# A change to a kernel

A Trainium2 kernel in Tile. Each change is traced through the code before it is run; then its result is given, and at the end why.

## The inputs

From the reference program:

~~~python
D_MODEL = 1024
BATCH = 1
SEQ = 512
DEPTH = 2
NUM_META = 16
MIX_WIDTH = D_MODEL
ATTN_HEADS = D_MODEL // 256
QK_NOPE_DIM = 128
QK_ROPE_DIM = 64
V_HEAD_DIM = 128
Q_LORA_RANK = 3 * D_MODEL // 8
KV_LORA_RANK = D_MODEL // 4
ATTN_WIDTH = ATTN_HEADS * V_HEAD_DIM
ATTN_SCALE = 1.0 / math.sqrt(QK_NOPE_DIM + QK_ROPE_DIM)
ROPE_THETA = 10000.0
Q_BLOCK = 128
SSM_WIDTH = MIX_WIDTH - ATTN_WIDTH
SSM_GROUP = 16
SSM_GROUPS = SSM_WIDTH // SSM_GROUP
SSM_STATE = 64
SSM_CHUNK = 128
DT_MIN = 0.001
DT_MAX = 0.1
IN_WIDTH = Q_LORA_RANK + KV_LORA_RANK + QK_ROPE_DIM + SSM_WIDTH
FFN_HIDDEN = -(-8 * D_MODEL // (3 * 256)) * 256
RMS_EPS = 1e-6
kernel_name = "hymba_mla_s5_hybrid_block"
~~~

The reference program's inputs, by name, type and shape:

~~~text
x: float32 [1, 512, 1024]
meta_tokens: float32 [16, 1024]
norm_mix_g: float32 [2, 1024]
w_in: float32 [2, 1024, 1216]
q_norm_g: float32 [2, 384]
w_uq: float32 [2, 384, 768]
kv_norm_g: float32 [2, 256]
w_ukv: float32 [2, 256, 1024]
ssm_a_re: float32 [2, 32, 64]
ssm_a_im: float32 [2, 32, 64]
ssm_log_dt: float32 [2, 32]
ssm_b_re: float32 [2, 32, 64, 16]
ssm_b_im: float32 [2, 32, 64, 16]
ssm_c_re: float32 [2, 32, 16, 64]
ssm_c_im: float32 [2, 32, 16, 64]
ssm_d: float32 [2, 512]
w_glu: float32 [2, 512, 512]
attn_out_g: float32 [2, 512]
ssm_out_g: float32 [2, 512]
w_o: float32 [2, 1024, 1024]
norm_ffn_g: float32 [2, 1024]
w_gate: float32 [2, 1024, 2816]
w_up: float32 [2, 1024, 2816]
w_down: float32 [2, 2816, 1024]
final_norm_g: float32 [1024]
~~~

## The kernel

This version passes the check below. Parts that the changes do not touch are left out, as marked.

~~~python
import math
from contextlib import ExitStack
import numpy as np
import concourse.bass as bass
import concourse.tile as tile
from concourse import mybir
from concourse._compat import with_exitstack
F32 = mybir.dt.float32
F32R = mybir.dt.float32r
BF16 = mybir.dt.bfloat16
I32 = mybir.dt.int32
AF = mybir.ActivationFunctionType
ALU = mybir.AluOpType
AX = mybir.AxisListType
D = 1024
SEQ = 512
DEPTH = 2
NM = 16
L = SEQ + NM
HALF = L // 2
NH = 4
G = 32
HC = 16
CT = 8
NC = L // CT
FFN = 2816
NHT = FFN // 128
EPS = 1e-6
SCALE = 1.0 / math.sqrt(192.0)
FFN_PHASES = (8, 7, 7)
MAGIC = 12582912.0
WC = 1024
SW = 576
TW = 72
GAIN = {}
_c = 0
for _n, _k in (("mix", 8), ("q", 3), ("kv", 2), ("attn", 4), ("ssm", 4), ("ffn", 8), ("d", 4)):
    GAIN[_n] = (_c, _k)
    _c += _k
GAINS_L = _c
GAINS = GAINS_L * DEPTH + 8
@with_exitstack
def trunk(ctx: ExitStack, tc: tile.TileContext, A, out, dbg=None):
    nc = tc.nc
    dbg = dbg or {}
    def pool(name, bufs=1, **kw):
        return ctx.enter_context(tc.tile_pool(name=name, bufs=bufs, **kw))
    cp, wp, pp, gp = pool("cp"), pool("wp", 2), pool("pp", 22), pool("gp", 4)
    sp, qp, tp, np_ = pool("sp", 6), pool("qp", 11), pool("tp", 18), pool("np", 12)
    ps, ps1 = pool("ps", 3, space=bass.MemoryType.PSUM), pool("ps1", 2, space=bass.MemoryType.PSUM)
    dp = pool("dp", space=bass.MemoryType.DRAM)
    V, S, P, T = nc.vector, nc.scalar, nc.gpsimd, nc.tensor
    def pair(name):
        return pp.tile([128, 2, L], F32R, tag="pair", name=name)
    def single(name, w=L, p=sp):
        t = p.tile([128, SW], F32, tag="single", name=name)
        return t[:, :w]
    def side(name, w=L):
        return single(name, w, qp)
    def wide(name):
        return sp.tile([128, 1360], F32, tag="wide", name=name, bufs=2)
    def acc2(name="acc"):
        return ps.tile([128, 2, 512], F32, tag="acc", name=name)
    def halves(ap):
        return ap.rearrange("p (a b) -> p a b", a=2)
    def pv(p):
        return p[:, :, 0:HALF]
    def dump(name, ap):
        if name in dbg:
            nc.sync.dma_start(dbg[name], ap)
    def tt(e, o, a, b, op):
        e.tensor_tensor(out=o, in0=a, in1=b, op=op)
    def mul(e, o, a, b):
        tt(e, o, a, b, ALU.mult)
    h = []
    for k in range(8):
        t = cp.tile([128, L], F32, name=f"h{k}")
        nc.sync.dma_start(t, A["hT"][:, k, :])
        h.append(t)
    cst = cp.tile([128, 386], F32, name="cst")
    nc.scalar.dma_start(cst, A["cst"])
    gains = cp.tile([128, GAINS], F32, name="gains")
    nc.scalar.dma_start(gains, A["gains"])
    ident, ones = cst[:, 0:128], cst[:, 128:256]
    sneg, spos = cst[:, 384:385], cst[:, 385:386]
    identb = cp.tile([128, 128], BF16, name="identb")
    maskb = cp.tile([128, 128], BF16, name="maskb")
    S.copy(identb, ident)
    S.copy(maskb, cst[:, 256:384])
    def gain(l, n, k):
        c, _ = GAIN[n]
        c += l * GAINS_L + k
        return gains[:, c:c + 1]
    def wload(src, lo_on=V):
        n = src.shape[-1]
        raw = wp.tile([128, WC], F32, tag="raw", name="raw", bufs=3)
        nc.sync.dma_start(raw[:, :n], src)
        hi = wp.tile([128, WC], F32R, tag="whi", name="whi")
        lo = wp.tile([128, WC], F32R, tag="wlo", name="wlo")
        S.copy(hi[:, :n], raw[:, :n])
        tt(lo_on, lo[:, :n], raw[:, :n], hi[:, :n].bitcast(F32), ALU.subtract)
        return hi, lo
    def product(acc, w, off, xs):
        hi, lo = w
        n = len(xs)
        for k, x in enumerate(xs):
            c = slice(off + k * 128, off + (k + 1) * 128)
            for j, (wt, xi) in enumerate(((hi, 0), (hi, 1), (lo, 0))):
                for a in range(2):
                    T.matmul(acc[:, a, 0:HALF], wt[:, c], x[:, xi, a * HALF:(a + 1) * HALF],
                             start=k == 0 and j == 0, stop=k == n - 1 and j == 2)
    def linear(xs, src, evac, lo_on=V, ms=None):
        K = len(xs)
        per = src.shape[-1] // (K * 128)
        for c in range(src.shape[0]):
            if ms is not None and c not in ms:
                continue
            w = wload(src[c], lo_on)
            for i in range(per):
                acc = acc2()
                product(acc, w, i * K * 128, xs)
                evac(c * per + i, acc)
                yield
    def run(g):
        for _ in g:
            pass
    def split(dst, src, scale=None):
        hi, lo = dst
        if scale is None:
            S.copy(hi, src)
            tt(V, lo, src, hi.bitcast(F32), ALU.subtract)
        else:
            S.activation(hi, src, AF.Copy, scale=scale)
            V.scalar_tensor_tensor(out=lo, in0=src, scalar=scale, in1=hi.bitcast(F32), op0=ALU.mult, op1=ALU.subtract)
    class Squares:
        def __init__(self, name, get=single, on=V):
            self.acc, self.name, self.get, self.on = None, name, get, on
        def add(self, src):
            if self.acc is None:
                self.acc = self.get(self.name)
                S.activation(self.acc, src, AF.Square)
            else:
                t = self.get(self.name + "t")
                S.activation(t, src, AF.Square)
                tt(self.on, self.acc, self.acc, t, ALU.add)
    def rsqrt(y, t, m):
        V.tensor_single_scalar(out=t.bitcast(I32), in_=m.bitcast(I32), scalar=1, op=ALU.logical_shift_right)
        V.tensor_scalar(out=y.bitcast(I32), in0=t.bitcast(I32), scalar1=-1, scalar2=0x5F3759DF, op0=ALU.mult, op1=ALU.add)
        for _ in range(3):
            mul(V, t, y, y)
            V.scalar_tensor_tensor(out=t, in0=t, scalar=-0.5, in1=m, op0=ALU.mult, op1=ALU.mult)
            V.scalar_tensor_tensor(out=y, in0=t, scalar=1.5, in1=y, op0=ALU.add, op1=ALU.mult)
    norms = [0]
    def rnorm(sq, n, eps=EPS, get=single, cols=None):
        acc = acc2("nacc")
        for a in range(2):
            T.matmul(acc[0:1, a, 0:HALF], ones[:, 0:1], sq[:, a * HALF:(a + 1) * HALF], start=True, stop=True)
        row = single("row")[0:1]
        S.activation(halves(row), acc[0:1, :, 0:HALF], AF.Copy, scale=1.0 / n, bias=eps)
        w = np_.tile([NC, 3 * CT], F32, tag="nw", name="nw", bufs=2)
        m, y, t = (w[:, i * CT:(i + 1) * CT] for i in range(3))
        nc.sync.dma_start(m, row)
        rsqrt(y, t, m)
        d = dp.tile([1, L], F32, name=f"norm{norms[0]}")
        norms[0] += 1
        nc.sync.dma_start(d, y)
        r = get("nr")
        nc.sync.dma_start(r, d.to_broadcast([128, L]))
        if cols is not None:
            nc.sync.dma_start(cols[0:16, 0:1], d[:, 0:16].rearrange("a p -> p a"))
            nc.sync.dma_start(cols[:, 1:5], d[:, 16:L].rearrange("a (i p) -> p (a i)", p=128))
        return r
    NL = G
    prm, mats = {}, {}
    def small(name):
        return tp.tile([128, NL], F32, tag="small", name=name)
    def prep_small(l):
        E = V
# ... lines 179 to 182 left out
        def rnd(o, x, c):
            E.tensor_scalar(out=o, in0=x, scalar1=c, scalar2=MAGIC, op0=ALU.mult, op1=ALU.add)
            E.tensor_scalar(out=o, in0=o, scalar1=-MAGIC, scalar2=None, op0=ALU.add)
        def stt(o, a, s, b, op0, op1):
            E.scalar_tensor_tensor(out=o, in0=a, scalar=s, in1=b, op0=op0, op1=op1)
        def exp(o, x):
# ... lines 189 to 197 left out
            e = tp.tile([128, NL], I32, tag="int", name="e", bufs=2)
# ... lines 199 to 202 left out
        dt, mag, x, th = small("dt"), small("mag"), small("x"), small("th")
# ... lines 204 to 224 left out
        m, am, b = small("m"), small("am"), small("b")
# ... lines 226 to 245 left out
        tq = tp.tile([128, 4 * NL], F32, tag="tq", name="tq", bufs=2)
        tq = tq.rearrange("p (t g) -> p t g", t=4)
        def cmul(re, im, d, n, a0, br, bi):
            br, bi = (x.unsqueeze(1).to_broadcast([128, n, NL]) for x in (br, bi))
            t1 = tq[:, 0:n]
            dr, di, ar, ai = re[:, d:d + n], im[:, d:d + n], re[:, a0:a0 + n], im[:, a0:a0 + n]
            mul(E, dr, ar, br)
            mul(E, t1, ai, bi)
            tt(E, dr, dr, t1, ALU.subtract)
            mul(E, di, ar, bi)
            mul(E, t1, ai, br)
            tt(E, di, di, t1, ALU.add)
# ... lines 258 to 262 left out
        CR, CI = small("CR"), small("CI")
# ... lines 264 to 268 left out
        V.reciprocal(out=den, in_=den)
# ... lines 270 to 277 left out
        cc = tp.tile([128, 4 * NL], F32, tag="cc", name="cc", bufs=1)
# ... lines 279 to 287 left out
        S.activation(pr, pr, AF.Copy, scale=spos)
        S.activation(pi, pi, AF.Copy, scale=-1.0)
        yield
        mag8 = cp.tile([128, NL], F32, tag="mag8", name="mag8", bufs=DEPTH)
# ... lines 292 to 294 left out
        def square(dr, di, ar, ai):
            q = small("q")
            mul(E, q, ai, ai)
            mul(E, dr, ar, ar)
            tt(E, dr, dr, q, ALU.subtract)
            stt(di, ar, 2.0, ai, ALU.mult, ALU.mult)
        def power2(a, n):
            for i in range(n):
                b2 = small("e0"), small("e1")
                square(*b2, *a)
                a = b2
            return a
# ... lines 307 to 325 left out
        prm.update(prr=prr, pir=pir, CR=CRk, CIn=CIn, CIp=CIp, prs=pr, pim=pi, lo=lo, hi=hi)
    def prep_tables(l, q, ea, eb):
        gs = slice(q * 8, q * 8 + 8)
        def big(ap, ax, n):
            return ap[:, :, gs].rearrange("p t g -> p g t").unsqueeze(ax).to_broadcast([128, 8, 9, 8])
        hi = [big(x, 3, 9) for x in prm["hi"]]
        lo = [big(x, 2, 8) for x in prm["lo"]]
        v = lambda ap: ap.rearrange("p (g a b) -> p g a b", g=8, b=8)
        dst = dp.tile([128, 2 * 8 * TW], F32, name=f"tab{l}_{q}")
        for x, E in ((0, ea), (1, eb)):
            t, c = side("tab", 8 * TW), side("tabt", 8 * TW)
            mul(E, v(t), hi[0], lo[x])
            mul(E, v(c), hi[1], lo[1 - x])
            tt(E, t, t, c, ALU.add if x else ALU.subtract)
            nc.sync.dma_start(dst[:, x * 8 * TW:(x + 1) * 8 * TW], t)
            yield
        mats["tab", l, q] = dst
    def prep_mats(l, u, ea, eb):
        g0 = u * 4
        gs = slice(g0, g0 + 4)
        raw = side("bc", 512)
        nc.scalar.dma_start(raw[:, 0:256], A["ssmbc"][l, u])
        b1, b2, c1, c2 = (raw[:, i * 64:(i + 1) * 64].rearrange("p (g h) -> p g h", g=4) for i in range(4))
        def bh(ap):
            return ap[:, gs].unsqueeze(2).to_broadcast([128, 4, HC])
        bb1, bb2, t = (raw[:, i * 64:(i + 1) * 64].rearrange("p (g h) -> p g h", g=4) for i in (4, 5, 6))
        for o, x, y, ci in ((bb1, b1, b2, "CIn"), (bb2, b2, b1, "CIp")):
            mul(ea, o, x, bh(prm["CR"]))
            mul(ea, t, y, bh(prm[ci]))
            tt(ea, o, o, t, ALU.add)
        yield
        def power(E, dst, tmp, x1, x2, p1, p2, n):
            def bt(ap):
                return ap.unsqueeze(2).to_broadcast([128, 4, n, HC])
            def bp(ap):
                return ap[:, :, gs].rearrange("p t g -> p g t").unsqueeze(3).to_broadcast([128, 4, n, HC])
            mul(E, dst, bt(x1), bp(p1))
            mul(E, tmp, bt(x2), bp(p2))
            tt(E, dst, dst, tmp, ALU.add)
        v4 = lambda ap: ap.rearrange("p (g t h) -> p g t h", g=4, h=HC)
        X, tmp = side("X", 512), side("Xt", 512)
        power(ea, v4(X), v4(tmp), bb1, bb2, prm["prr"], prm["pir"], 8)
        pt = ps1.tile([128, 512], F32, tag="one", name="pt")
        for g in range(4):
            T.transpose(pt[:, g * 128:(g + 1) * 128], X[:, g * 128:(g + 1) * 128], ident)
        XT = side("XT", 512)
        S.copy(XT, pt)
        dst = dp.tile([128, 512], F32, name=f"xt{l}_{u}")
        nc.sync.dma_start(dst, XT)
        mats["xt", l, u] = dst
        yield
        C, tmp = side("C", 576), side("Ct", 576)
        power(eb, v4(C), v4(tmp), c1, c2, prm["prs"], prm["pim"], 9)
        dst = dp.tile([128, 4, 128], F32, name=f"c8{l}_{u}")
        nc.sync.dma_start(dst, C.rearrange("p (g w) -> p g w", g=4)[:, :, 16:144])
        mats["c8", l, u] = dst
        pk = ps1.tile([128, 512], F32, tag="one", name="pk")
        for g in range(4):
            T.matmul(pk[0:16, g * 128:(g + 1) * 128], bb1[:, g, :], C[:, g * 144:g * 144 + 128], start=True, stop=True)
        K = side("K", 512)
        S.copy(K[0:16], pk[0:16])
        dst = dp.tile([16, 512], F32, name=f"k{l}_{u}")
        nc.sync.dma_start(dst, K[0:16])
        mats["k", l, u] = dst
        yield
    def prep(l, ea, eb):
        yield from prep_small(l)
        for q in range(4):
            yield from prep_quarter(l, q, ea, eb)
    def prep_quarter(l, q, ea, eb):
        yield from prep_tables(l, q, ea, eb)
        for u in range(2):
            yield from prep_mats(l, q * 2 + u, ea, eb)
    def norm_in(l, n):
        xs = []
        for k in range(8):
            x = pair("x")
            split((x[:, 0], x[:, 1]), h[k], gain(l, n, k))
            xs.append(x)
        sq = Squares("sq", on=P)
        for k in range(8):
            sq.add(h[k])
        return xs, rnorm(sq.acc, D)
    def ssm_states(l, q, ud):
        U = side("U")
        nc.sync.dma_start(U.rearrange("p (g c) -> p g c", c=NC), ud[q].rearrange("j (h g) c -> (j h) g c", h=HC))
        va = acc2("va")
        for hf in range(2):
            xt = side("xt", 512)
            nc.sync.dma_start(xt, mats["xt", l, q * 2 + hf])
            for i in range(4):
                g = hf * 4 + i
                T.matmul(va[:, hf, i * NC:(i + 1) * NC], xt[:, i * 128:(i + 1) * 128], U[:, g * NC:(g + 1) * NC], start=True, stop=True)
        yield
        ct, st = side("ct", 8 * TW), side("st", 8 * TW)
        for x, t in enumerate((ct, st)):
            nc.sync.dma_start(t, mats["tab", l, q][:, x * 8 * TW:(x + 1) * 8 * TW])
        gc = lambda ap: ap.rearrange("p (g c) -> p g c", c=TW)[:, :, 0:NC]
        g3 = lambda ap: ap.rearrange("p (g c) -> p g c", c=NC)
        ga = lambda ap: ap.rearrange("p (a g c) -> p a g c", a=2, c=TW)[:, :, :, 0:NC]
        pa = lambda ap: pv(ap).rearrange("p a (g c) -> p a g c", c=NC)
        fa = lambda ap: ap.rearrange("p (a g c) -> p a g c", a=2, c=NC)
        v, t = side("v"), side("vt")
        for b in (0, 64):
            o = 64 - b
            mul(V, fa(t)[o:o + 64], pa(va)[b:b + 64], ga(st)[b:b + 64])
        mul(V, fa(v), pa(va), ga(ct))
        tt(V, v, v, t, ALU.add)
        mg = side("mg")
        P.memset(g3(mg)[:, :, 0:1], 0.0)
        m8 = prm["mag8", l][:, q * 8:q * 8 + 8]
        S.copy(g3(mg)[:, :, 1:NC], m8.unsqueeze(2).to_broadcast([128, 8, NC - 1]))
        z = t
        V.tensor_tensor_scan(z, mg, v, 0.0, ALU.mult, ALU.add)
        yield
        sv = side("S")
        s3 = g3(sv)
        P.memset(s3[:, :, 0:1], 0.0)
        for b in (0, 64):
            o = 64 - b
            mul(V, g3(v)[o:o + 64], g3(z)[b:b + 64], gc(st)[b:b + 64])
        mul(V, g3(mg), g3(z), gc(ct))
        tt(V, s3[:, :, 1:NC], g3(mg)[:, :, 0:NC - 1], g3(v)[:, :, 0:NC - 1], ALU.subtract)
        dump(f"S{l}_{q}", sv)
        yield
        return U, sv
    def ssm_out(l, q, U, sv, ud, yd, G2):
        ya = acc2("ya")
        for hf in range(2):
            mt = side("mt", 512)
            mt3 = mt.rearrange("p (g w) -> p g w", g=4)
            P.memset(mt, 0.0)
            kd = mats["k", l, q * 2 + hf].rearrange("p (g w) -> p g w", g=4)
            for i in range(8):
                nc.sync.dma_start(mt3[i * 16:(i + 1) * 16, :, i * 16:128], kd[:, :, 0:128 - 16 * i])
            c8 = side("c8", 512)
            nc.sync.dma_start(c8, mats["c8", l, q * 2 + hf].rearrange("p g w -> p (g w)"))
            for i in range(4):
                g = hf * 4 + i
                o = ya[:, hf, i * NC:(i + 1) * NC]
                T.matmul(o, mt3[:, i, :], U[:, g * NC:(g + 1) * NC], start=True, stop=False)
                T.matmul(o, c8[:, i * 128:(i + 1) * 128], sv[:, g * NC:(g + 1) * NC], start=False, stop=True)
        ys = side("ys")
        S.copy(halves(ys), pv(ya))
        nc.sync.dma_start(yd[q].rearrange("j (h g) c -> (j h) g c", h=HC), ys.rearrange("p (g c) -> p g c", c=NC))
        yield
        y, u = side("y"), side("u2")
        nc.sync.dma_start(y.rearrange("p (j c) -> p j c", j=CT), yd[q].rearrange("j p c -> p j c"))
        nc.sync.dma_start(u.rearrange("p (j c) -> p j c", j=CT), ud[q].rearrange("j p c -> p j c"))
        V.scalar_tensor_tensor(out=y, in0=u, scalar=gain(l, "d", q), in1=y, op0=ALU.mult, op1=ALU.add)
        t = u
        S.activation(t, y, AF.Square)
        S.activation(t, t, AF.Copy, scale=0.044715, bias=1.0)
        mul(V, t, t, y)
        S.activation(t, t, AF.Tanh, scale=math.sqrt(2.0 / math.pi))
        V.scalar_tensor_tensor(out=t, in0=t, scalar=1.0, in1=y, op0=ALU.add, op1=ALU.mult)
        x = gp.tile([128, 2, L], F32R, tag="g2", name="G2")
        split((x[:, 0], x[:, 1]), t)
        G2.append(x)
        dump(f"g{l}_{q}", t)
        yield
    def ssm(l, ud, yd, G2):
        for q in range(4):
            if l == 0:
                yield from prep_quarter(l, q, V, P)
            U, sv = yield from ssm_states(l, q, ud)
            yield from ssm_out(l, q, U, sv, ud, yd, G2)
    def layer(l, nxt):
        xs, R = norm_in(l, "mix")
        first = prep_small(0) if l == 0 else iter(())
        cq, ckv = [None] * 3, [None] * 2
        kr = pair("kr")
        sqq, sqkv = Squares("sqq", on=P), Squares("sqkv", on=P)
        rope = {}
        def rope_to(dst, src):
            tab, sw = single("rt"), single("sw")
            nc.sync.dma_start(tab, A["rope"][:, 0:L])
            for b in range(4):
                S.copy(sw[b * 32:(b + 1) * 32], src[(b ^ 1) * 32:((b ^ 1) + 1) * 32])
            mul(V, src, src, tab)
            tab = single("rt")
            nc.sync.dma_start(tab, A["rope"][:, L:2 * L])
            mul(V, sw, sw, tab)
            tt(V, src, src, sw, ALU.add)
            split((dst[:, 0], dst[:, 1]), src)
        ud = [dp.tile([CT, 128, NC], F32, name=f"ud{l}_{q}") for q in range(4)]
        yd = [dp.tile([CT, 128, NC], F32, name=f"yd{l}_{q}") for q in range(4)]
        def ev_in(m, acc):
            if m < 4:
                u = side("u")
                perm = "p a (c j) -> p a c j"
                tt(V, u.rearrange("p (j a c) -> p a c j", a=2, j=CT), pv(acc).rearrange(perm, j=CT),
                   halves(R).rearrange(perm, j=CT), ALU.mult)
                nc.sync.dma_start(ud[m].rearrange("j p c -> p j c"), u.rearrange("p (j c) -> p j c", j=CT))
                dump(f"u{l}_{m}", u)
                return
            t = single("z")
            tt(V, halves(t), pv(acc), halves(R), ALU.mult)
            if m == 6:
                rope_to(kr, t)
                return
            if m < 6:
                i, xs2, sq, g = m - 4, ckv, sqkv, "kv"
            else:
                i, xs2, sq, g = m - 7, cq, sqq, "q"
            x = pair("c" + g)
            split((x[:, 0], x[:, 1]), t, gain(l, g, i))
            sq.add(t)
            xs2[i] = x
        for _ in linear(xs, A["w_in"][l], ev_in, P):
            next(first, None)
        run(first)
        G2 = []
        sd = ssm(l, ud, yd, G2)
        rv = np_.tile([128, 5], F32, tag="rv", name="rv", bufs=1)
        Rkv = rnorm(sqkv.acc, 256, cols=rv)
        Rq = rnorm(sqq.acc, 384)
        tt0 = [0, 16, 144, 272, 400]
        kn, qn, qr = [None] * 4, [None] * 4, [None] * 2
        def scaled(dst, r):
            def ev(m, acc):
                t = single("z")
                tt(V, halves(t), pv(acc), halves(r), ALU.mult)
                x = pair("qk")
                if m >= 4:
                    rope_to(x, t)
                    qr[m - 4] = x
                else:
                    split((x[:, 0], x[:, 1]), t)
                    dst[m] = x
            return ev
        def step(g, n=1):
            for _ in range(n):
                next(g, None)
        step(sd, 3)
        for _ in linear(ckv, A["w_uk"][l], scaled(kn, Rkv), P):
            pass
        step(sd, 3)
        vs = []
        wv = wload(A["w_uv"][l], P)
        for i in range(5):
            n = 16 if i == 0 else 128
            pvv = ps1.tile([128, 512], F32, tag="one", name="pvv")
            for k in range(2):
                for j, (xi, wt) in enumerate(((0, wv[0]), (0, wv[1]), (1, wv[0]))):
                    T.matmul(pvv, ckv[k][:, xi, tt0[i]:tt0[i] + 128], wt[:, k * 512:(k + 1) * 512],
                             start=k == 0 and j == 0, stop=k == 1 and j == 2)
            x = pair("v")
            split((x[0:n, 0, 0:512], x[0:n, 1, 0:512]), pvv[0:n], rv[0:n, i:i + 1])
            vs.append(x)
        for _ in linear(cq, A["w_uq"][l], scaled(qn, Rq), P):
            step(sd)
        am, sqa = [], Squares("sqa", on=P)
        ends = [16, 144, 272, 400, 528]
        def scores(hd):
            rows = slice(64 * (hd % 2), 64 * (hd % 2) + 64)
            Ps, Pw, off = [], wide("P"), 0
            for i in range(5):
                n, w = (16 if i == 0 else 128), ends[i]
                acc = acc2("sc")
                spans = [(0, 0, max(256, w))] if i < 4 else [(0, 0, HALF), (1, HALF, HALF)]
                qs = slice(tt0[i], tt0[i] + 128)
                for a, s0, sn in spans:
                    o, ks = acc[:, a, 0:sn], slice(s0, s0 + sn)
                    for j, (qi, ki) in enumerate(((0, 0), (0, 1), (1, 0))):
                        T.matmul(o, qn[hd][:, qi, qs], kn[hd][:, ki, ks], start=j == 0, stop=False)
                        T.matmul(o, qr[hd // 2][rows, qi, qs], kr[rows, ki, ks], start=False,
                                 stop=j == 2 and i == 4 and a == 0)
                dg = acc[:, 0, 0:16] if i == 0 else acc[:, 0, w - 128:w] if i < 4 else acc[:, 1, 136:264]
                mw = 16 if i == 0 else 128
                T.matmul(dg, identb, maskb[:, 0:mw], start=False, stop=True)
                sv = acc[0:n, 0, 0:w] if i < 4 else acc[0:n, :, 0:HALF]
                Pi = Pw[:, off:off + w]
                off += w
                po = Pi[0:n, 0:w] if i < 4 else halves(Pi)[0:n]
                st3 = np_.tile([128, 4], F32, tag="st", name="st")
                V.tensor_reduce(out=st3[0:n, 0:1], in_=sv, axis=AX.X if i < 4 else AX.XY, op=ALU.max)
                V.tensor_scalar(out=st3[0:n, 1:2], in0=st3[0:n, 0:1], scalar1=-SCALE, scalar2=None, op0=ALU.mult)
                S.activation(po, sv, AF.Exp, bias=st3[0:n, 1:2], scale=SCALE, accum_out=st3[0:n, 2:3])
                V.reciprocal(out=st3[0:n, 3:4], in_=st3[0:n, 2:3])
                V.tensor_scalar(out=Pi[0:n, 0:w], in0=Pi[0:n, 0:w], scalar1=st3[0:n, 3:4], scalar2=None, op0=ALU.mult)
                Ps.append(Pi)
            return Ps
        def values(hd, Ps):
            tiles = [pair("PT") for _ in range(4)]
            PT = [tiles[0], tiles[1], tiles[2], tiles[3], tiles[3]]
            base = [0, 0, 0, 256, 0]
            P.memset(tiles[2][:, :, 0:128].bitcast(F32), 0.0)
            P.memset(tiles[3][:, :, 256:384].bitcast(F32), 0.0)
            for j in range(5):
                sn, s0 = (16 if j == 0 else 128), tt0[j]
                pt = acc2("ptr")
                for i in range(j, 5):
                    n = 16 if i == 0 else 128
                    o = pt[0:sn, 1, 256:272] if i == 0 else pt[0:sn, (i - 1) // 2, ((i - 1) % 2) * 128:((i - 1) % 2) * 128 + 128]
                    T.transpose(o, Ps[i][0:n, s0:s0 + sn], ident[0:n, 0:n])
                x = PT[j]
                def part(c0, c1, src):
                    n = src.shape[0]
                    v = (lambda ap: ap) if len(src.shape) == 2 else halves
                    split((v(x[0:n, 0, c0:c1]), v(x[0:n, 1, c0:c1])), src)
                if j < 2:
                    part(0, 512, pt[0:sn, :, 0:256])
                    if j == 0:
                        part(512, 528, pt[0:sn, 1, 256:272])
                elif j == 2:
                    part(128, 256, pt[:, 0, 128:256])
                    part(256, 512, pt[:, 1, 0:256])
                elif j == 3:
                    part(0, 256, pt[:, 1, 0:256])
                else:
                    part(384, 512, pt[:, 1, 128:256])
            acc = acc2("pvo")
            for a in range(2):
                js = range(3) if a == 0 else range(5)
                for j in js:
                    sn = 16 if j == 0 else 128
                    w = 272 if j == 0 and a == 1 else 256
                    c = a * 256 - (256 if j == 3 else 0)
                    for z, (vi, pi) in enumerate(((0, 0), (0, 1), (1, 0))):
                        T.matmul(acc[:, a, 0:w], vs[j][0:sn, vi, hd * 128:(hd + 1) * 128], PT[j][0:sn, pi, c:c + w],
                                 start=j == 0 and z == 0, stop=j == js[-1] and z == 2)
            ao = single("ao")
            S.copy(halves(ao[:, 16:528]), acc[:, :, 0:256])
            S.copy(ao[:, 0:16], acc[:, 1, 256:272])
            x = pair("am")
            split((x[:, 0], x[:, 1]), ao, gain(l, "attn", hd))
            sqa.add(ao)
            am.append(x)
            dump(f"ao{l}_{hd}", ao)
        old = None
        for hd in range(NH):
            new = scores(hd)
            step(sd, 2)
            if old is not None:
                values(hd - 1, old)
                step(sd, 2)
            old = new
        values(NH - 1, old)
        run(sd)
        Ra = rnorm(sqa.acc, 512)
        sm, sqs = [], Squares("sqs", on=P)
        def ev_glu(m, acc):
            th, g2 = single("gl"), single("g2")
            S.activation(halves(th), pv(acc), AF.Tanh, scale=0.25)
            tt(P, g2, G2[m][:, 0].bitcast(F32), G2[m][:, 1].bitcast(F32), ALU.add)
            V.scalar_tensor_tensor(out=g2, in0=th, scalar=1.0, in1=g2, op0=ALU.add, op1=ALU.mult)
            sqs.add(g2)
            x = pair("sm")
            split((x[:, 0], x[:, 1]), g2, gain(l, "ssm", m))
            sm.append(x)
        run(linear(G2, A["w_glu"][l], ev_glu, P))
        def ev_attn(m, acc):
            t = single("wo")
            tt(V, halves(t), pv(acc), halves(Ra), ALU.mult)
            tt(P, h[m], h[m], t, ALU.add)
        Rs = rnorm(sqs.acc, 512, 16 * EPS)
        run(linear(am, A["w_oa"][l], ev_attn, V))
        def ev_ssm(m, acc):
            t = single("wo")
            tt(V, halves(t), pv(acc), halves(Rs), ALU.mult)
            hv = h[m].rearrange("p (c j) -> p j c", j=CT)
            tt(V, hv, hv, t.rearrange("p (j c) -> p j c", j=CT), ALU.add)
        run(linear(sm, A["w_os"][l], ev_ssm, V))
        for k in range(8):
            dump(f"hm{l}_{k}", h[k])
        xs, R = norm_in(l, "ffn")
        R2 = single("R2")
        S.activation(R2, R, AF.Copy, scale=0.5)
        t0 = 0
        for ph in FFN_PHASES:
            hid = []
            for i in range(t0, t0 + ph):
                wg = wload(A["w_gate"][l, i])
                ga = acc2("ga")
                product(ga, wg, 0, xs)
                wu = wload(A["w_up"][l, i])
                ua = acc2("ua")
                product(ua, wu, 0, xs)
                gt = wide("g")
                g, th = gt[:, 0:L], gt[:, L:2 * L]
                u = th
                tt(V, halves(g), pv(ga), halves(R), ALU.mult)
                S.activation(th, g, AF.Tanh, scale=0.5)
                V.scalar_tensor_tensor(out=g, in0=th, scalar=1.0, in1=g, op0=ALU.add, op1=ALU.mult)
                tt(V, halves(u), pv(ua), halves(R2), ALU.mult)
                mul(V, g, g, u)
                x = pair("hid")
                split((x[:, 0], x[:, 1]), g)
                hid.append(x)
                step(nxt, 2)
            for m in range(8):
                w = wload(A["w_down"][l, m][:, t0 * 128:(t0 + ph) * 128])
                acc = acc2("da")
                product(acc, w, 0, hid)
                tt(V, halves(h[m]), pv(acc), halves(h[m]), ALU.add)
            t0 += ph
        run(nxt)
        for k in range(8):
            dump(f"hf{l}_{k}", h[k])
    for l in range(DEPTH):
        layer(l, prep(l + 1, P, P) if l + 1 < DEPTH else iter(()))
    sq = Squares("sq")
    for k in range(8):
        sq.add(h[k])
    acc = acc2("nacc")
    for a in range(2):
        T.matmul(acc[:, a, 0:HALF], ones, sq.acc[:, a * HALF:(a + 1) * HALF], start=True, stop=True)
    m, y, t = single("fm"), single("fy"), single("ft")
    V.tensor_scalar(out=halves(m), in0=pv(acc), scalar1=1.0 / D, scalar2=EPS, op0=ALU.mult, op1=ALU.add)
    rsqrt(y, t, m)
    for k in range(8):
        o = single("o")
        V.scalar_tensor_tensor(out=o, in0=h[k], scalar=gains[:, GAINS_L * DEPTH + k:GAINS_L * DEPTH + k + 1], in1=y,
                               op0=ALU.mult, op1=ALU.mult)
        nc.sync.dma_start(out[:, k, :], o[:, NM:])
def _tiles(w, per):
    l, k, m = w.shape
    k, m = k // 128, m // 128
    w = w.reshape(l, k, 128, m // per, per, 128).transpose(0, 3, 2, 4, 1, 5)
    return np.ascontiguousarray(w).reshape(l, m // per, 128, per * k * 128)
def _constants():
    cst = np.zeros((128, 386), np.float32)
    cst[:, 0:128] = np.eye(128)
    cst[:, 128:256] = 1.0
    cst[:, 256:384] = np.where(np.arange(128)[None, :] <= np.arange(128)[:, None], 0.0, -1e30)
    cst[:, 384] = np.where(np.arange(128) < 64, -1.0, 1.0)
    cst[:, 385] = -cst[:, 384]
    inv = (1.0 / (np.float32(10000.0) ** (np.arange(0, 64, 2, dtype=np.float32) / np.float32(64)))).astype(np.float32)
    ang = np.arange(L, dtype=np.float32)[:, None] * inv[None, :]
    c, s = np.cos(ang).T, np.sin(ang).T
    rope = np.concatenate([np.concatenate([c, c, c, c]), np.concatenate([-s, s, -s, s])], axis=1).astype(np.float32)
    return cst, np.ascontiguousarray(rope)
def _layout(i):
    perm = np.arange(512).reshape(4, 8, 16).transpose(0, 2, 1).reshape(-1)
# ... lines 761 to 766 left out
    a["w_in"] = _tiles(cols, 1)
# ... lines 768 to 774 left out
    a["w_glu"] = _tiles(i["w_glu"][:, perm][:, :, perm], 2)
    a["w_oa"] = _tiles(i["w_o"][:, :512], 2)
# ... lines 777 to 780 left out
    def col(v, k):
        return v.reshape(k, 128).T
# ... lines 783 to 788 left out
    re, im = (np.concatenate([x, x], axis=2).transpose(0, 2, 1) for x in (i["ssm_a_re"], i["ssm_a_im"]))
    dt = np.broadcast_to(i["ssm_log_dt"][:, None, :], (DEPTH, 128, G))
    a["ssmp"] = np.concatenate([re, im, dt], axis=2)
    def gph(x):
        return x.transpose(0, 2, 1, 3).reshape(DEPTH, 64, 8, 64).transpose(0, 2, 1, 3)
    br, bi = gph(i["ssm_b_re"]), gph(i["ssm_b_im"])
    cr, ci = gph(i["ssm_c_re"].transpose(0, 1, 3, 2)), gph(i["ssm_c_im"].transpose(0, 1, 3, 2))
    top = np.concatenate([br, bi, cr, ci], axis=3)
    bot = np.concatenate([bi, br, ci, cr], axis=3)
    a["ssmbc"] = np.concatenate([top, bot], axis=2)
    a["cst"], a["rope"] = _constants()
    return {k: np.ascontiguousarray(v) for k, v in a.items()}
def build(arrays, debug=()):
    import concourse.bacc as bacc
    nc = bacc.Bacc("TRN2", target_bir_lowering=False, num_devices=1)
    A = {k: nc.dram_tensor(k, v.shape, mybir.dt.from_np(v.dtype), kind="ExternalInput").ap() for k, v in arrays.items()}
    out = nc.dram_tensor("out", [128, 8, SEQ], F32, kind="ExternalOutput").ap()
    dbg = {n: nc.dram_tensor("dbg_" + n, [128, L], F32, kind="ExternalOutput").ap() for n in debug}
    with tile.TileContext(nc) as tc:
        trunk(tc, A, out, dbg)
    return nc
def kernel(**inputs):
    from concourse.bass_utils import run_bass_kernel_spmd
    arrays = _layout({k: np.asarray(v) for k, v in inputs.items()})
    nc = build(arrays)
    r = run_bass_kernel_spmd(nc, [arrays], core_ids=[0])
    o = r.results[0]["out"]
    return np.ascontiguousarray(o.transpose(2, 1, 0)).reshape(1, SEQ, D)
~~~

## The check

Each version is built for the chip and then run in the instruction-level simulator with its race detector on. The run must end, and the outputs must be finite and agree with the reference within bounds. A version can fail by a data race, a semaphore race, a deadlock, NaN or inf, wrong values, a read of memory that it has not written, or a refusal by the build. The simulator fills memory that was never written with NaN and refuses most reads of bytes that still belong to an earlier tile. Tile gives a tile its slot at its first write; tiles of one tag take their slots in the order in which the code first writes them, while other ready work may be reordered; a deadlock over slots is found when the kernel is built.

## Change 1, to the kernel above

~~~diff
--- before.py
+++ after.py
@@ -28,6 +28,7 @@
 EPS = 1e-6
 SCALE = 1.0 / math.sqrt(192.0)
 FFN_PHASES = (8, 7, 7)
+WEAVE = ((2, 2, 1), (1, 1, 1))
 MAGIC = 12582912.0
 WC = 1024
 SW = 576
@@ -45,7 +46,7 @@
     dbg = dbg or {}
     def pool(name, bufs=1, **kw):
         return ctx.enter_context(tc.tile_pool(name=name, bufs=bufs, **kw))
-    cp, wp, pp, gp = pool("cp"), pool("wp", 2), pool("pp", 22), pool("gp", 4)
+    cp, wp, pp = pool("cp"), pool("wp", 2), pool("pp", 25)
     sp, qp, tp, np_ = pool("sp", 6), pool("qp", 11), pool("tp", 18), pool("np", 12)
     ps, ps1 = pool("ps", 3, space=bass.MemoryType.PSUM), pool("ps1", 2, space=bass.MemoryType.PSUM)
     dp = pool("dp", space=bass.MemoryType.DRAM)
@@ -83,6 +84,9 @@
     nc.scalar.dma_start(gains, A["gains"])
     ident, ones = cst[:, 0:128], cst[:, 128:256]
     sneg, spos = cst[:, 384:385], cst[:, 385:386]
+    rope = cp.tile([128, 2 * L], F32, name="rope")
+    nc.scalar.dma_start(rope, A["rope"])
+    rcos, rsin = rope[:, 0:L], rope[:, L:2 * L]
     identb = cp.tile([128, 128], BF16, name="identb")
     maskb = cp.tile([128, 128], BF16, name="maskb")
     S.copy(identb, ident)
@@ -112,15 +116,18 @@
     def linear(xs, src, evac, lo_on=V, ms=None):
         K = len(xs)
         per = src.shape[-1] // (K * 128)
-        for c in range(src.shape[0]):
-            if ms is not None and c not in ms:
-                continue
+        late = None
+        for c in range(src.shape[0]) if ms is None else ms:
             w = wload(src[c], lo_on)
             for i in range(per):
                 acc = acc2()
                 product(acc, w, i * K * 128, xs)
-                evac(c * per + i, acc)
+                if late is not None:
+                    evac(*late)
+                late = c * per + i, acc
                 yield
+        evac(*late)
+        yield
     def run(g):
         for _ in g:
             pass
@@ -152,11 +159,12 @@
             V.scalar_tensor_tensor(out=y, in0=t, scalar=1.5, in1=y, op0=ALU.add, op1=ALU.mult)
     norms = [0]
     def rnorm(sq, n, eps=EPS, get=single, cols=None):
-        acc = acc2("nacc")
+        row = single("row")[0:1]
         for a in range(2):
-            T.matmul(acc[0:1, a, 0:HALF], ones[:, 0:1], sq[:, a * HALF:(a + 1) * HALF], start=True, stop=True)
-        row = single("row")[0:1]
-        S.activation(halves(row), acc[0:1, :, 0:HALF], AF.Copy, scale=1.0 / n, bias=eps)
+            acc = ps1.tile([128, 512], F32, tag="one", name="nacc")
+            c = slice(a * HALF, (a + 1) * HALF)
+            T.matmul(acc[0:1, 0:HALF], ones[:, 0:1], sq[:, c], start=True, stop=True)
+            S.activation(row[:, c], acc[0:1, 0:HALF], AF.Copy, scale=1.0 / n, bias=eps)
         w = np_.tile([NC, 3 * CT], F32, tag="nw", name="nw", bufs=2)
         m, y, t = (w[:, i * CT:(i + 1) * CT] for i in range(3))
         nc.sync.dma_start(m, row)
@@ -396,16 +404,20 @@
         yield from prep_tables(l, q, ea, eb)
         for u in range(2):
             yield from prep_mats(l, q * 2 + u, ea, eb)
-    def norm_in(l, n):
-        xs = []
-        for k in range(8):
-            x = pair("x")
-            split((x[:, 0], x[:, 1]), h[k], gain(l, n, k))
-            xs.append(x)
-        sq = Squares("sq", on=P)
-        for k in range(8):
-            sq.add(h[k])
-        return xs, rnorm(sq.acc, D)
+    class Normed:
+        def __init__(self, l, n):
+            self.l, self.n, self.xs, self.r = l, n, [], None
+            self.sq = Squares("sq")
+        def add(self, k):
+            if self.n is not None:
+                x = pair("x")
+                split((x[:, 0], x[:, 1]), h[k], gain(self.l, self.n, k))
+                self.xs.append(x)
+            self.sq.add(h[k])
+        def R(self):
+            if self.r is None:
+                self.r = rnorm(self.sq.acc, D)
+            return self.r
     def ssm_states(l, q, ud):
         U = side("U")
         nc.sync.dma_start(U.rearrange("p (g c) -> p g c", c=NC), ud[q].rearrange("j (h g) c -> (j h) g c", h=HC))
@@ -431,21 +443,19 @@
             mul(V, fa(t)[o:o + 64], pa(va)[b:b + 64], ga(st)[b:b + 64])
         mul(V, fa(v), pa(va), ga(ct))
         tt(V, v, v, t, ALU.add)
-        mg = side("mg")
-        P.memset(g3(mg)[:, :, 0:1], 0.0)
-        m8 = prm["mag8", l][:, q * 8:q * 8 + 8]
-        S.copy(g3(mg)[:, :, 1:NC], m8.unsqueeze(2).to_broadcast([128, 8, NC - 1]))
         z = t
-        V.tensor_tensor_scan(z, mg, v, 0.0, ALU.mult, ALU.add)
-        yield
-        sv = side("S")
-        s3 = g3(sv)
-        P.memset(s3[:, :, 0:1], 0.0)
+        for g in range(8):
+            m8 = prm["mag8", l][:, q * 8 + g:q * 8 + g + 1].to_broadcast([128, NC])
+            V.tensor_tensor_scan(g3(z)[:, g], m8, g3(v)[:, g], 0.0, ALU.mult, ALU.add)
+        yield
         for b in (0, 64):
             o = 64 - b
             mul(V, g3(v)[o:o + 64], g3(z)[b:b + 64], gc(st)[b:b + 64])
-        mul(V, g3(mg), g3(z), gc(ct))
-        tt(V, s3[:, :, 1:NC], g3(mg)[:, :, 0:NC - 1], g3(v)[:, :, 0:NC - 1], ALU.subtract)
+        mul(V, gc(ct), g3(z), gc(ct))
+        sv = t
+        s3 = g3(sv)
+        P.memset(s3[:, :, 0:1], 0.0)
+        tt(V, s3[:, :, 1:NC], gc(ct)[:, :, 0:NC - 1], g3(v)[:, :, 0:NC - 1], ALU.subtract)
         dump(f"S{l}_{q}", sv)
         yield
         return U, sv
@@ -479,33 +489,32 @@
         mul(V, t, t, y)
         S.activation(t, t, AF.Tanh, scale=math.sqrt(2.0 / math.pi))
         V.scalar_tensor_tensor(out=t, in0=t, scalar=1.0, in1=y, op0=ALU.add, op1=ALU.mult)
-        x = gp.tile([128, 2, L], F32R, tag="g2", name="G2")
+        x = pair("G2")
         split((x[:, 0], x[:, 1]), t)
         G2.append(x)
         dump(f"g{l}_{q}", t)
         yield
-    def ssm(l, ud, yd, G2):
+    def ssm(l, ud, yd, G2, ready):
+        if l == 0:
+            yield from prep_small(0)
         for q in range(4):
             if l == 0:
                 yield from prep_quarter(l, q, V, P)
+            while q not in ready:
+                yield
             U, sv = yield from ssm_states(l, q, ud)
             yield from ssm_out(l, q, U, sv, ud, yd, G2)
-    def layer(l, nxt):
-        xs, R = norm_in(l, "mix")
-        first = prep_small(0) if l == 0 else iter(())
+    def layer(l, nin, nout, nxt):
+        R = nin.R
         cq, ckv = [None] * 3, [None] * 2
         kr = pair("kr")
         sqq, sqkv = Squares("sqq", on=P), Squares("sqkv", on=P)
-        rope = {}
         def rope_to(dst, src):
-            tab, sw = single("rt"), single("sw")
-            nc.sync.dma_start(tab, A["rope"][:, 0:L])
+            sw = single("sw")
             for b in range(4):
                 S.copy(sw[b * 32:(b + 1) * 32], src[(b ^ 1) * 32:((b ^ 1) + 1) * 32])
-            mul(V, src, src, tab)
-            tab = single("rt")
-            nc.sync.dma_start(tab, A["rope"][:, L:2 * L])
-            mul(V, sw, sw, tab)
+            mul(V, src, src, rcos)
+            mul(V, sw, sw, rsin)
             tt(V, src, src, sw, ALU.add)
             split((dst[:, 0], dst[:, 1]), src)
         ud = [dp.tile([CT, 128, NC], F32, name=f"ud{l}_{q}") for q in range(4)]
@@ -515,12 +524,13 @@
                 u = side("u")
                 perm = "p a (c j) -> p a c j"
                 tt(V, u.rearrange("p (j a c) -> p a c j", a=2, j=CT), pv(acc).rearrange(perm, j=CT),
-                   halves(R).rearrange(perm, j=CT), ALU.mult)
+                   halves(R()).rearrange(perm, j=CT), ALU.mult)
                 nc.sync.dma_start(ud[m].rearrange("j p c -> p j c"), u.rearrange("p (j c) -> p j c", j=CT))
+                ready.add(m)
                 dump(f"u{l}_{m}", u)
                 return
             t = single("z")
-            tt(V, halves(t), pv(acc), halves(R), ALU.mult)
+            tt(V, halves(t), pv(acc), halves(R()), ALU.mult)
             if m == 6:
                 rope_to(kr, t)
                 return
@@ -532,11 +542,15 @@
             split((x[:, 0], x[:, 1]), t, gain(l, g, i))
             sq.add(t)
             xs2[i] = x
-        for _ in linear(xs, A["w_in"][l], ev_in, P):
-            next(first, None)
-        run(first)
         G2 = []
-        sd = ssm(l, ud, yd, G2)
+        ready = set()
+        sd = ssm(l, ud, yd, G2, ready)
+        ra, rb, rc = WEAVE[l]
+        def step(g, n=1):
+            for _ in range(n):
+                next(g, None)
+        for m in linear(nin.xs, A["w_in"][l], ev_in, P):
+            step(sd, ra)
         rv = np_.tile([128, 5], F32, tag="rv", name="rv", bufs=1)
         Rkv = rnorm(sqkv.acc, 256, cols=rv)
         Rq = rnorm(sqq.acc, 384)
@@ -554,13 +568,8 @@
                     split((x[:, 0], x[:, 1]), t)
                     dst[m] = x
             return ev
-        def step(g, n=1):
-            for _ in range(n):
-                next(g, None)
-        step(sd, 3)
         for _ in linear(ckv, A["w_uk"][l], scaled(kn, Rkv), P):
-            pass
-        step(sd, 3)
+            step(sd, rb)
         vs = []
         wv = wload(A["w_uv"][l], P)
         for i in range(5):
@@ -573,13 +582,14 @@
             x = pair("v")
             split((x[0:n, 0, 0:512], x[0:n, 1, 0:512]), pvv[0:n], rv[0:n, i:i + 1])
             vs.append(x)
+            step(sd, rb)
         for _ in linear(cq, A["w_uq"][l], scaled(qn, Rq), P):
-            step(sd)
+            step(sd, rb)
         am, sqa = [], Squares("sqa", on=P)
         ends = [16, 144, 272, 400, 528]
-        def scores(hd):
+        def scores(hd, Ps):
             rows = slice(64 * (hd % 2), 64 * (hd % 2) + 64)
-            Ps, Pw, off = [], wide("P"), 0
+            Pw, off = wide("P"), 0
             for i in range(5):
                 n, w = (16 if i == 0 else 128), ends[i]
                 acc = acc2("sc")
@@ -605,7 +615,7 @@
                 V.reciprocal(out=st3[0:n, 3:4], in_=st3[0:n, 2:3])
                 V.tensor_scalar(out=Pi[0:n, 0:w], in0=Pi[0:n, 0:w], scalar1=st3[0:n, 3:4], scalar2=None, op0=ALU.mult)
                 Ps.append(Pi)
-            return Ps
+                yield
         def values(hd, Ps):
             tiles = [pair("PT") for _ in range(4)]
             PT = [tiles[0], tiles[1], tiles[2], tiles[3], tiles[3]]
@@ -635,6 +645,7 @@
                     part(0, 256, pt[:, 1, 0:256])
                 else:
                     part(384, 512, pt[:, 1, 128:256])
+                yield
             acc = acc2("pvo")
             for a in range(2):
                 js = range(3) if a == 0 else range(5)
@@ -653,17 +664,19 @@
             sqa.add(ao)
             am.append(x)
             dump(f"ao{l}_{hd}", ao)
-        old = None
+            yield
+        old = iter(())
         for hd in range(NH):
-            new = scores(hd)
-            step(sd, 2)
-            if old is not None:
-                values(hd - 1, old)
-                step(sd, 2)
-            old = new
-        values(NH - 1, old)
+            Ps = []
+            new = scores(hd, Ps)
+            for _ in range(6):
+                step(new)
+                step(old)
+                step(sd, rc)
+            old = values(hd, Ps)
+        for _ in old:
+            step(sd, rc)
         run(sd)
-        Ra = rnorm(sqa.acc, 512)
         sm, sqs = [], Squares("sqs", on=P)
         def ev_glu(m, acc):
             th, g2 = single("gl"), single("g2")
@@ -674,60 +687,74 @@
             x = pair("sm")
             split((x[:, 0], x[:, 1]), g2, gain(l, "ssm", m))
             sm.append(x)
-        run(linear(G2, A["w_glu"][l], ev_glu, P))
+        Ra = []
         def ev_attn(m, acc):
+            if not Ra:
+                Ra.append(rnorm(sqa.acc, 512))
             t = single("wo")
-            tt(V, halves(t), pv(acc), halves(Ra), ALU.mult)
+            tt(V, halves(t), pv(acc), halves(Ra[0]), ALU.mult)
             tt(P, h[m], h[m], t, ALU.add)
-        Rs = rnorm(sqs.acc, 512, 16 * EPS)
-        run(linear(am, A["w_oa"][l], ev_attn, V))
+        Rs = []
         def ev_ssm(m, acc):
+            if not Rs:
+                Rs.append(rnorm(sqs.acc, 512, 16 * EPS))
             t = single("wo")
-            tt(V, halves(t), pv(acc), halves(Rs), ALU.mult)
+            tt(V, halves(t), pv(acc), halves(Rs[0]), ALU.mult)
             hv = h[m].rearrange("p (c j) -> p j c", j=CT)
             tt(V, hv, hv, t.rearrange("p (j c) -> p j c", j=CT), ALU.add)
+            nf.add(m)
+        nf = Normed(l, "ffn")
+        run(linear(am, A["w_oa"][l], ev_attn, V, (0, 1)))
+        run(linear(G2, A["w_glu"][l], ev_glu, P))
+        run(linear(am, A["w_oa"][l], ev_attn, V, (2, 3)))
         run(linear(sm, A["w_os"][l], ev_ssm, V))
         for k in range(8):
             dump(f"hm{l}_{k}", h[k])
-        xs, R = norm_in(l, "ffn")
-        R2 = single("R2")
-        S.activation(R2, R, AF.Copy, scale=0.5)
+        R2 = []
+        def ev_up(i, ga, ua, hid):
+            if not R2:
+                R2.append(single("R2"))
+                S.activation(R2[0], nf.R(), AF.Copy, scale=0.5)
+            gt = wide("g")
+            g, th = gt[:, 0:L], gt[:, L:2 * L]
+            tt(V, halves(g), pv(ga), halves(nf.R()), ALU.mult)
+            S.activation(th, g, AF.Tanh, scale=0.5)
+            V.scalar_tensor_tensor(out=g, in0=th, scalar=1.0, in1=g, op0=ALU.add, op1=ALU.mult)
+            tt(V, halves(th), pv(ua), halves(R2[0]), ALU.mult)
+            mul(V, g, g, th)
+            x = pair("hid")
+            split((x[:, 0], x[:, 1]), g)
+            hid.append(x)
         t0 = 0
         for ph in FFN_PHASES:
             hid = []
+            last = t0 + ph == NHT
             for i in range(t0, t0 + ph):
                 wg = wload(A["w_gate"][l, i])
                 ga = acc2("ga")
-                product(ga, wg, 0, xs)
+                product(ga, wg, 0, nf.xs)
                 wu = wload(A["w_up"][l, i])
                 ua = acc2("ua")
-                product(ua, wu, 0, xs)
-                gt = wide("g")
-                g, th = gt[:, 0:L], gt[:, L:2 * L]
-                u = th
-                tt(V, halves(g), pv(ga), halves(R), ALU.mult)
-                S.activation(th, g, AF.Tanh, scale=0.5)
-                V.scalar_tensor_tensor(out=g, in0=th, scalar=1.0, in1=g, op0=ALU.add, op1=ALU.mult)
-                tt(V, halves(u), pv(ua), halves(R2), ALU.mult)
-                mul(V, g, g, u)
-                x = pair("hid")
-                split((x[:, 0], x[:, 1]), g)
-                hid.append(x)
+                product(ua, wu, 0, nf.xs)
+                ev_up(i, ga, ua, hid)
                 step(nxt, 2)
             for m in range(8):
                 w = wload(A["w_down"][l, m][:, t0 * 128:(t0 + ph) * 128])
                 acc = acc2("da")
                 product(acc, w, 0, hid)
                 tt(V, halves(h[m]), pv(acc), halves(h[m]), ALU.add)
+                if last:
+                    nout.add(m)
             t0 += ph
         run(nxt)
         for k in range(8):
             dump(f"hf{l}_{k}", h[k])
+    norms_in = [Normed(0, "mix"), Normed(1, "mix"), Normed(None, None)]
+    for k in range(8):
+        norms_in[0].add(k)
     for l in range(DEPTH):
-        layer(l, prep(l + 1, P, P) if l + 1 < DEPTH else iter(()))
-    sq = Squares("sq")
-    for k in range(8):
-        sq.add(h[k])
+        layer(l, norms_in[l], norms_in[l + 1], prep(l + 1, P, P) if l + 1 < DEPTH else iter(()))
+    sq = norms_in[DEPTH].sq
     acc = acc2("nacc")
     for a in range(2):
         T.matmul(acc[:, a, 0:HALF], ones, sq.acc[:, a * HALF:(a + 1) * HALF], start=True, stop=True)
@@ -804,7 +831,7 @@
     A = {k: nc.dram_tensor(k, v.shape, mybir.dt.from_np(v.dtype), kind="ExternalInput").ap() for k, v in arrays.items()}
     out = nc.dram_tensor("out", [128, 8, SEQ], F32, kind="ExternalOutput").ap()
     dbg = {n: nc.dram_tensor("dbg_" + n, [128, L], F32, kind="ExternalOutput").ap() for n in debug}
-    with tile.TileContext(nc) as tc:
+    with tile.TileContext(nc, schedule_with_timeline_sim=True) as tc:
         trunk(tc, A, out, dbg)
     return nc
 def kernel(**inputs):
~~~

### Trace

1. The diff, in order.
- `WEAVE` is a new constant of step counts.
- Pools: `gp` (4 pair-sized slots) goes and `pp` grows from 22 to 25.
- `rope` becomes a resident `cp` tile [128, 1056] F32, with `rcos` and `rsin`.
- `linear` evacuates one product late (`late`), and `ms` becomes the iterated list.
- `rnorm` uses two one-bank `ps1` tiles in place of an `acc` tile.
- `norm_in` becomes the class `Normed`, filled per k.
- `ssm_states` drops `mg` and `S`, runs eight scans, and reuses `ct` and `t`.
- `G2` moves to tag "pair".
- `ssm` takes `ready` and runs `prep_small(0)`.
- `scores` and `values` become generators, woven with `sd`.
- `w_oa` is split around `w_glu`; `Ra` and `Rs` become lazy.
- The FFN uses `ev_up` and `nout.add`; the tail uses `norms_in[DEPTH].sq`.
- `schedule_with_timeline_sim=True` is set.

2. SBUF. A pair is 2·528·4 = 4224 bytes per partition. Before, 22 + 4 = 26 such slots; after, 25 plus `rope` at 2·528·4 = 4224. The growth is exactly 0 bytes. `_constants` builds `rope` as four 32-row blocks by 2L columns, so the DMA shapes match, and the tile's only writer precedes `mul(V, src, src, rcos)`.

3. `linear`. With ten `w_in` chunks the first trip has `late` None, so product 0 is followed by a yield. Trip 1 issues product 1, then `evac(0)`. Trip 9 issues product 9, then `evac(8)`; `evac(*late)` after the loop handles 9, followed by an eleventh yield. For `w_oa`, 8 output blocks at two per chunk make 4 chunks: (0, 1) gives m 0–3 and (2, 3) gives 4–7. Every caller exhausts the generator, so no block is lost.

4. Does the late evacuation exhaust the three "acc" slots? Across a yield one `acc` waits in `late`. `sd` may also hold `va`, because `ssm_states` yields between its matmuls and `mul(V, fa(v), pa(va), ga(ct))`. The next `acc2()` is then the third. `evac(*late)` follows at once and frees one.
   `ya` is copied before its yield, so `late` plus `ya` is two. `evac` may call `rnorm`, which now takes `ps1.tile(... tag="one", name="nacc")`; had it still taken `acc`, a fourth would have been needed. The peak is exactly 3 of 3, and each tile's release depends only on earlier code.

5. PSUM totals: 3 tiles of 2 banks plus 2 of 1 bank is 8, as before. In `rnorm`, half a writes 264 fp32 in one bank and `S.activation(row[:, c], ...)` copies it out; `pt`, `pk` and `pvv` are consumed within their steps. In the FFN `ga` and `ua` are two accs, and `prep` takes only `ps1`. Collisions per bank are kept off by Tile's dependencies inside a tile and by separate banks between live tiles.

6. "pair" slots, 25, counted in code order.
- `w_in`: xs 8 + ckv 2 + kr 1 + cq 3 = 14, plus at most 4 G2 = 18.
- End of `w_uq`: kr 1, cq 3, kn 4, vs 5, qn 4, qr 2 = 19, plus G2 4 = 23.
- hd = 1: kr 1, kn 3, qn 3, qr 2, vs 5 = 14, PT 4, am 1, G2 4 = 23. If the last reads of head 0 are not yet done, they belong to earlier code and can finish.
- hd = 3 is smaller on q and k: kn 1, qn 1, qr 1, kr 1, vs 5, PT 4, am 3, G2 4 = 20.
- `w_glu`: G2 4, am 4, sm 4 = 12; then `nf` 8 beside sm 4.
- FFN: xs 8 + hid 8 = 16; last `w_down` phase: hid 7 + new xs 8, or 23 with the old xs counted.
All stay within 25.

7. "single" slots, 6. `w_in` at m = 8: R, sqkv, sqq, z, sqqt = 5. `w_glu`: Ra, sqs acc, gl, g2, sqst = 5. `w_os`: Rs, wo, nf's acc and its temporary = 4. `rnorm` for Rq: Rkv, sqq, row, nr = 4. Attention: sqa, ao, sqat = 3. FFN end: R, R2, nout's acc and temporary = 4. Tail: acc, fm, fy, ft = 4. No tag runs short, and since same-tag tiles are first written in code order, the earliest unissued instruction can always get its slot.

8. Does weaving break the two "P" slots? In an iteration `step(new)` runs six times: five yields, then the end. `values` yields five times in its j loop and once after `am.append(x)`, so the sixth `step(old)` finishes it. Hence `P` of hd − 1 is fully read before `scores(hd+1)` takes a third tile. `Ps` is complete when `values(hd, Ps)` first runs, since a generator body starts on its first `next`.

9. The scan. Before, `mg` held 0 at column 0 of each group, restarting the state over one 528-long scan. Now each g scans 66 columns with initial 0.0: state = m8·state + v, whose first value is v[0]. Same recurrence. `m8` is column q·8+g; for q = 3, g = 7 that is 31, the last of 32. The operand is a [128, 1] column broadcast with step 0; all inputs start at partition 0, so the quadrant rule that the Trainium skill gives for two SBUF inputs is met.

10. Reuse of tiles. `mul(V, gc(ct), g3(z), gc(ct))` overwrites `ct` at identical addresses, so each element is read before its own write; a two-source op has no split-half mode per the Trainium skill, so the overlap hazard for copies does not apply. `ct`'s earlier use with `va` is done by then.
    `sv = t` is the storage of `z`. Both swapped products and the `ct` product read `z` earlier in the code; then `P.memset(s3[:, :, 0:1], 0.0)` and the V subtraction write it. Tile sees the write-after-read on that tile, across GpSimd as well. Columns 1–65 come from products 0–64, as before, and column 0 is zero: every byte that the matmul reads is written.

11. Could `ssm_states` read `ud[q]` before it exists? `while q not in ready: yield` holds it until `ready.add(m)`, which follows the store in code; the DRAM tile carries the dependency. In layer 0, 11 yields at two steps only run `prep_small` and some tables. All four m < 4 are evacuated inside the `w_in` loop, so `run(sd)` cannot spin. `prm` for layer 1 is updated only in the FFN, after `run(sd)`.

12. Order of the norms. `nf.add(m)` runs after both adds into `h[m]`, because every `w_oa` block precedes `w_os`. `Ra` is computed after the last head; `Rs` after `w_glu` filled `sqs`. `nf` is bound before `ev_ssm` runs. `last` is 15 + 7 == 22, true only for the third phase, so `nout.add(m)` sees final `h[m]`. `Normed(None, None)` skips splitting and collects only squares for the tail.

13. Partly left out: `_layout`, `exp`, `prep_small`; none of them is edited. The Trainium skill does not say how the timeline-driven scheduler differs; dependencies and slot order still come from Tile, so it bears on order, not on values.

14. Weighing: no fault was found. The tightest place is the "acc" tag at 3 of 3, closed by `evac(*late)` directly after `product`. The riskiest new access is `sv` written over `z`, closed by `mul(V, gc(ct), g3(z), gc(ct))` standing before `sv = t` under tracked dependencies. The forecast is a pass, with the remaining doubt on the builder's scheduling flag.

Verdict before the run: it passes the check (chance of passing: 84 in 100).

### Result

The version passed the check.

## Why change 1 passed

A near version produced NaN or inf:

~~~text
NonfiniteError: ud1_0_8082 has 67584 nan elements, 100%
~~~

From that version to this one:

~~~diff
--- before.py
+++ after.py
@@ -495,5 +495,5 @@
         dump(f"g{l}_{q}", t)
         yield
-    def ssm(l, ud, yd, G2):
+    def ssm(l, ud, yd, G2, ready):
         if l == 0:
             yield from prep_small(0)
@@ -501,4 +501,6 @@
             if l == 0:
                 yield from prep_quarter(l, q, V, P)
+            while q not in ready:
+                yield
             U, sv = yield from ssm_states(l, q, ud)
             yield from ssm_out(l, q, U, sv, ud, yd, G2)
@@ -525,4 +527,5 @@
                    halves(R()).rearrange(perm, j=CT), ALU.mult)
                 nc.sync.dma_start(ud[m].rearrange("j p c -> p j c"), u.rearrange("p (j c) -> p j c", j=CT))
+                ready.add(m)
                 dump(f"u{l}_{m}", u)
                 return
@@ -541,5 +544,6 @@
             xs2[i] = x
         G2 = []
-        sd = ssm(l, ud, yd, G2)
+        ready = set()
+        sd = ssm(l, ud, yd, G2, ready)
         ra, rb, rc = WEAVE[l]
         def step(g, n=1):
~~~

The break point is layer 1, where `WEAVE[1]` starts with 1 and `ssm` has no preparation to run. `linear` evacuates one product late, so its first yield comes after product 0 and before `evac(0)`. The caller's `step(sd, ra)` would then enter `ssm_states(1, 0, ud)` and emit the load of `ud[0]` into `U` before `ev_in(0, ...)` has emitted the store. Dependencies follow the order of emission, so that load would wait for nothing.

`while q not in ready: yield` prevents this. `ready.add(m)` stands after the store in `ev_in`, so the load of `ud[1]` and every other one is emitted only after its own store.

The near version lacks exactly these lines, and its message names `ud1_0`: 67584 = 8 · 128 · 66, the whole [CT, 128, NC] tile, 100% NaN, which is memory never written. Layer 0 is spared there: `prep_small(0)` has at least one printed yield and `prep_quarter` eight, so its first load comes no earlier than step 10, in trip 4 at two steps a trip, after `evac(0)` in trip 1. The rule comes from the code and the check's NaN fill: a consumer must be emitted after its producer.

On a chip. No chip run of this version is shown, and a pass in the simulator leaves that open.

The trace in hindsight. The forecast was right. Step 11 decided it: it asked whether `ud[q]` could be read too early and closed that with the `while` line, though it never ran layer 1's first trip, and step 14 ranked `sv` over `z` higher.

Step 4 is false: "a fourth would have been needed". No `va` is live whenever an evacuation calls `rnorm`, so an `acc` there would make at most three. Step 11's "only run prep_small and some tables" rests on left-out yields: 22 steps stay there only with at least 20 yields in `prep_small`. Step 7's "No tag runs short" never counted `qp`'s eleven. The pass settles the doubts about slots and the scheduling flag, in the simulator.

To carry over. When evacuation is delayed by one product and a consumer generator is woven into the same loop, run the first trip of every layer and check that each store to DRAM is emitted before the load that reads it.
